# A change to a kernel

A Trainium2 kernel in Tile. Each change is traced through the code before it is run; then its result is given, and at the end why.

## The inputs

From the reference program:

~~~python
D_MODEL = 2048
BATCH = 1
SEQ = 1024
DEPTH = 1
CTX_LEN = 256
GRID_W = 64
N_DIR = 2
D_MIX = D_MODEL
SSD_WIDTH = D_MIX // 2
GDN_WIDTH = D_MIX - SSD_WIDTH
SSD_HEAD_DIM = 64
SSD_HEADS = SSD_WIDTH // SSD_HEAD_DIM
SSD_GROUPS = 2
SSD_HEADS_PER_GROUP = SSD_HEADS // SSD_GROUPS
SSD_STATE = 128
SSD_CONV_DIM = SSD_WIDTH + 2 * SSD_GROUPS * SSD_STATE
GDN_HEAD_DIM = 128
GDN_HEADS = GDN_WIDTH // GDN_HEAD_DIM
GDN_CONV_DIM = 3 * GDN_WIDTH
CONV_K = 5
CHUNK = 128
EPS = 1e-6
OFF_XBC = D_MIX
OFF_DT = OFF_XBC + SSD_CONV_DIM
OFF_QKV = OFF_DT + N_DIR * SSD_HEADS
OFF_BETA = OFF_QKV + GDN_CONV_DIM
OFF_ALPHA = OFF_BETA + N_DIR * GDN_HEADS
IN_DIM = OFF_ALPHA + N_DIR * GDN_HEADS
kernel_name = 'hybrid_ssd_gdn_prefix_dit'
_drawn_inputs = setup_inputs
def setup_inputs(seed: int = 0) -> dict:
    key = jax.random.key(seed)
    ks = jax.random.split(key, 20)
    f32 = jnp.float32
    def nrm(k, shape, s):
        return jax.random.normal(k, shape, f32) * s
    return {
        'x': nrm(ks[0], (BATCH, SEQ, D_MODEL), 1.0),
        'c': nrm(ks[1], (BATCH, D_MODEL), 1.0),
        'ctx': nrm(ks[2], (BATCH, CTX_LEN, D_MODEL), 1.0),
        'c_ctx': nrm(ks[3], (D_MODEL,), 1.0),
        'w_ada': nrm(ks[4], (DEPTH, D_MODEL, 3 * D_MODEL), 0.5 * D_MODEL ** -0.5),
        'b_ada': nrm(ks[5], (DEPTH, 3 * D_MODEL), 0.01),
        'pre_norm_w': 1.0 + nrm(ks[6], (DEPTH, D_MODEL), 0.05),
        'post_norm_w': 1.0 + nrm(ks[7], (DEPTH, D_MODEL), 0.05),
        'w_in': nrm(ks[8], (DEPTH, D_MODEL, IN_DIM), D_MODEL ** -0.5),
        'conv_ssd_w': nrm(ks[9], (DEPTH, CONV_K, SSD_CONV_DIM), CONV_K ** -0.5),
        'conv_ssd_b': nrm(ks[10], (DEPTH, SSD_CONV_DIM), 0.02),
        'conv_gdn_w': nrm(ks[11], (DEPTH, CONV_K, GDN_CONV_DIM), CONV_K ** -0.5),
        'ssd_a_log': jnp.log(jax.random.uniform(ks[12], (DEPTH, N_DIR, SSD_HEADS), f32, 1.0, 16.0)),
        'ssd_dt_bias': _dt_bias_init(ks[13], (DEPTH, N_DIR, SSD_HEADS)),
        'ssd_d': 1.0 + nrm(ks[14], (DEPTH, SSD_HEADS), 0.1),
        'ssd_norm_w': 1.0 + nrm(ks[15], (DEPTH, SSD_WIDTH), 0.05),
        'gdn_a_log': jnp.log(jax.random.uniform(ks[16], (DEPTH, N_DIR, GDN_HEADS), f32, 1.0, 16.0)),
        'gdn_dt_bias': _dt_bias_init(ks[17], (DEPTH, N_DIR, GDN_HEADS)),
        'gdn_norm_w': 1.0 + nrm(ks[18], (DEPTH, GDN_HEAD_DIM), 0.05),
        'w_out': nrm(ks[19], (DEPTH, D_MIX, D_MODEL), D_MIX ** -0.5),
    }
def setup_inputs(seed=0):
    import zlib
    import numpy as np
    out = dict(_drawn_inputs(seed))
    spreads = {}
    factors = {'ctx': 5.364,
     'c_ctx': 7.95,
     'b_ada': 4.902,
     'post_norm_w': 3.73,
     'conv_ssd_b': 7.994,
     'ssd_d': 4.766,
     'ssd_norm_w': 4.248,
     'gdn_norm_w': 7.333}
    for name, (base, spread) in spreads.items():
        noise = np.random.default_rng([zlib.crc32(name.encode()), seed]).standard_normal(out[name].shape)
        drawn = base * np.exp(spread * noise) if base else spread * noise
        out[name] = jnp.asarray(drawn.astype(out[name].dtype))
    for name, factor in factors.items():
        out[name] = (out[name] * factor).astype(out[name].dtype)
    return out
~~~

## The kernel

This version passes the check below. Parts that the changes do not touch are left out, as marked.

~~~python
from contextlib import ExitStack
import concourse.bass as bass
import concourse.tile as tile
from concourse import mybir
from concourse._compat import with_exitstack
F32 = mybir.dt.float32
F32R = mybir.dt.float32r
F16 = mybir.dt.float16
I32 = mybir.dt.int32
AF = mybir.ActivationFunctionType
ALU = mybir.AluOpType
P = 128
DM = 2048
KB = DM // P
KH = KB // 2
NL = 1024
NC = 256
T = NL + NC
NCH = T // P
NLC = NL // P
ROW = 64
EPS = 1e-6
NEG = -1.0e30
TOP = 2.0 ** 14
EXP_BITS = 0x7F800000
OFF_XBC = 2048
OFF_DT = 3584
OFF_QKV = 3616
OFF_BETA = 6688
class Layer:
    def __init__(self, ctx, tc, a, out):
        self.ctx, self.tc, self.nc, self.a, self.out = ctx, tc, tc.nc, a, out
        self.pool = lambda name, bufs=1, **kw: ctx.enter_context(tc.tile_pool(name=name, bufs=bufs, **kw))
        self.const = self.pool("const")
        self.psum = self.pool("psum", bufs=8, space=bass.MemoryType.PSUM)
        self.dram = self.pool("dram", space=bass.MemoryType.DRAM)
        self.ncopy = 0
    def ps(self, tag="m", bufs=6):
        return self.psum.tile([P, 512], F32, tag=tag, name="ps_" + tag, bufs=bufs)
    def psd(self):
        return self.ps("d", 2)
    def c(self, shape, name):
        return self.const.tile(shape, F32, tag=name, name=name)
    def transpose(self, out, in_):
        n = in_.shape[0]
        self.nc.tensor.transpose(out=out, in_=in_, identity=self.ident[:n, :n])
    def constants(self):
        nc = self.nc
        self.ident = self.c([P, P], "ident")
        self.ones = self.c([P, P], "ones")
        self.mask = self.st.tile([P, 2, P], F32, tag="mask", name="mask", bufs=1)
        self.mneg = self.c([P, 2, P], "mneg")
        nc.gpsimd.memset(self.ones, 1.0)
        nc.gpsimd.memset(self.ident, 0.0)
        nc.gpsimd.affine_select(out=self.ident, in_=self.ident, compare_op=ALU.not_equal, fill=1.0,
                                base=0, pattern=[[-1, P]], channel_multiplier=1)
        nc.gpsimd.memset(self.mneg, 0.0)
        for d, s in ((0, 1), (1, -1)):
            nc.gpsimd.affine_select(out=self.mask[:, d], in_=self.ones, compare_op=ALU.is_ge, fill=0.0,
                                    base=0, pattern=[[s, P]], channel_multiplier=-s)
            nc.gpsimd.affine_select(out=self.mneg[:, d], in_=self.mneg[:, d], compare_op=ALU.is_ge, fill=NEG,
                                    base=0, pattern=[[s, P]], channel_multiplier=-s)
        self.mhalf = self.c([P, 1], "mhalf")
        nc.gpsimd.memset(self.mhalf, -0.5)
        self.ysq = self.c([P, 9], "ysq")
        self.mone = self.c([P, 1], "mone")
        nc.gpsimd.memset(self.mone, -1.0)
        self.phalf = self.c([P, 1], "phalf")
        nc.gpsimd.memset(self.phalf, 0.5)
    def pow_(self, out, in_, e):
        n = in_.shape[-1]
        self.nc.gpsimd.tensor_tensor(out=out, in0=in_, in1=e.to_broadcast([P, n]), op=ALU.pow)
    def scale_of(self, pool, ssq, n=1):
        nc = self.nc
        pn = self.ps()
        for i in range(n):
            nc.tensor.matmul(out=pn[:, 0:1], lhsT=self.ones, rhs=ssq[:, i:i + 1], start=(i == 0), stop=(i == n - 1))
        t = pool.tile([P, 1], F32, tag="scl", name="scl", bufs=6)
        nc.vector.tensor_scalar(out=t, in0=pn[:, 0:1], scalar1=1e-30, scalar2=1e30, op0=ALU.max, op1=ALU.min)
        self.pow_(t, t, self.mhalf)
        nc.vector.tensor_scalar(out=t, in0=t, scalar1=TOP, scalar2=None, op0=ALU.mult)
        ti = t.bitcast(I32)
        nc.vector.tensor_scalar(out=ti, in0=ti, scalar1=EXP_BITS, scalar2=None, op0=ALU.bitwise_and)
        return t
    def inverse_of(self, pool, a, b):
        t = pool.tile([P, 1], F32, tag="inv", name="inv", bufs=6)
        self.nc.vector.tensor_tensor(out=t, in0=a, in1=b, op=ALU.mult)
        self.pow_(t, t, self.mone)
        return t
    def params(self):
        nc, a = self.nc, self.a
        ld = self.ctx_start.enter_context(self.tc.tile_pool(name="ld", bufs=1))
        r1 = ld.tile([112, P], F32, tag="r1", name="r1")
        r2 = ld.tile([81, P], F32, tag="r2", name="r2")
        r3 = ld.tile([120, P], F32, tag="r3", name="r3")
        rd = ld.tile([8, 2], F32, tag="rd", name="rd")
        rd2 = ld.tile([8, 2, 64], F32, tag="rd2", name="rd2")
        q = nc.sync.dma_start
        q(out=r1[0:16], in_=a["c"].rearrange("o (k p) -> (o k) p", p=P))
        q(out=r1[16:32], in_=a["c_ctx"].rearrange("(k p) -> k p", p=P))
        q(out=r1[32:80], in_=a["b_ada"].rearrange("o (k p) -> (o k) p", p=P))
        q(out=r1[80:96], in_=a["pre_norm_w"].rearrange("o (k p) -> (o k) p", p=P))
        q(out=r1[96:112], in_=a["post_norm_w"].rearrange("o (k p) -> (o k) p", p=P))
        q(out=r2[0:60], in_=a["conv_ssd_w"].rearrange("o t (k p) -> (o t k) p", p=P))
        q(out=r2[60:72], in_=a["conv_ssd_b"].rearrange("o (k p) -> (o k) p", p=P))
        q(out=r2[72:80], in_=a["ssd_norm_w"].rearrange("o (k p) -> (o k) p", p=P))
        q(out=r2[80:81], in_=a["gdn_norm_w"])
        q(out=r3, in_=a["conv_gdn_w"].rearrange("o t (k p) -> (o t k) p", p=P))
        q(out=rd, in_=a["ssd_d"].rearrange("o (b h) -> (o b) h", h=2))
        tn = ld.tile([32, P], F32, tag="tn", name="tn")
        nc.scalar.activation(out=tn, in_=r1[0:32], func=AF.Tanh, scale=0.5)
        nc.vector.scalar_tensor_tensor(out=tn, in0=tn, scalar=1.0, in1=r1[0:32], op0=ALU.add, op1=ALU.mult)
        nc.vector.tensor_scalar(out=r1[0:32], in0=tn, scalar1=0.5, scalar2=None, op0=ALU.mult)
        nc.vector.tensor_copy(out=rd2, in_=rd.unsqueeze(2).to_broadcast([8, 2, 64]))
        pt = self.ps()
        self.transpose(pt[:, 0:112], r1)
        self.transpose(pt[:, 112:193], r2)
        self.transpose(pt[:, 193:313], r3)
        self.transpose(pt[:, 313:321], rd2.rearrange("p a b -> p (a b)"))
        cols = self.c([P, 321], "cols")
        nc.vector.tensor_copy(out=cols, in_=pt[:, 0:321])
        cc = cols[:, 0:32].rearrange("p (j k) -> p k j", j=2)
        self.c4 = c4 = self.const.tile([P, KB, 4], F32R, tag="c4", name="c4")
        nc.vector.tensor_copy(out=c4[:, :, 0:2], in_=cc)
        nc.vector.tensor_tensor(out=c4[:, :, 2:4], in0=cc, in1=c4[:, :, 0:2].bitcast(F32), op=ALU.subtract)
        self.cw = ld.tile([P, KB, P], F32R, tag="cw", name="cw")
        nc.gpsimd.memset(self.cw.bitcast(F32), 0.0)
        nc.vector.tensor_copy(out=self.cw[:, :, 0:4], in_=c4.bitcast(F32))
        self.b_ada = cols[:, 32:80]
        self.pre_w = cols[:, 80:96]
        self.post_w = cols[:, 96:112]
        self.ssd_nw = cols[:, 184:192]
        self.gdn_nw = cols[:, 192:193]
        self.ssd_d = cols[:, 313:321]
        self.cw_ssd = self.c([P, 60], "cw_ssd")
        self.cb_ssd = self.c([P, 12], "cb_ssd")
        self.cw_gdn = self.c([P, 120], "cw_gdn")
        nc.vector.tensor_scalar(out=self.cw_ssd, in0=cols[:, 112:172], scalar1=0.5, scalar2=None, op0=ALU.mult)
        nc.vector.tensor_scalar(out=self.cb_ssd, in0=cols[:, 172:184], scalar1=0.5, scalar2=None, op0=ALU.mult)
        nc.vector.tensor_scalar(out=self.cw_gdn, in0=cols[:, 193:313], scalar1=0.5, scalar2=None, op0=ALU.mult)
    def start(self):
        nc, a = self.nc, self.a
        ld = self.st
        self.params()
        xs = ExitStack()
        xp = xs.enter_context(self.tc.tile_pool(name="xp", bufs=2))
        U = self.U = self.utp.tile([P, KB, T], F32, tag="u", name="u")
        U16 = U.bitcast(F16)
        self.u16 = [[U16[:, k, i * T:(i + 1) * T] for k in range(KB)] for i in range(2)]
        self.x_tiles(xp)
        self.sh = ld.tile([P, KB, 2], F32, tag="sh", name="sh", bufs=1)
        self.sc = ld.tile([P, KB, 2], F32, tag="sc", name="sc", bufs=1)
        zb = [8, 9, 10]
        wt = {m: self.w_raw(m * P, spare=(i > 0)) for i, m in enumerate(zb)}
        pz = {(m, h): self.psd() if i == 0 else self.ps() for i, m in enumerate(zb) for h in range(2)}
        for j2 in range(KB // 2):
            self.ada_block(ld, j2)
            for j in (2 * j2, 2 * j2 + 1):
                for m in zb:
                    for h in range(2):
                        nc.tensor.matmul(out=pz[m, h], lhsT=wt[m][j // KH][:, j % KH], rhs=U[:, j, h * 512:h * 512 + 512],
                                         start=(j == 0), stop=(j == KB - 1))
        for m in zb:
            for h in range(2):
                self.z_evac(m, h, pz[m, h], None)
        self.u_split(xp)
        xs.close()
    def u_split(self, ld):
        nc = self.nc
        ssq = ld.tile([P, 2], F32, tag="ssq", name="ssq", bufs=1)
        jk = ld.tile([P, KB * 2], F32, tag="jk", name="jk")
        for i, (src, f) in enumerate(((self.sc, (2.0 * DM) ** 0.5), (self.sh, 2.0 ** 0.5))):
            nc.scalar.activation(out=jk, in_=src.rearrange("p k s -> p (k s)"), func=AF.Square, scale=f * 1.01,
                                 accum_out=ssq[:, i:i + 1])
        self.us = self.c([P, 1], "us")
        nc.vector.tensor_copy(out=self.us, in_=self.scale_of(ld, ssq, 2))
        for k in range(KB):
            t = ld.tile([P, T], F32, tag="ut", name="ut", bufs=2)
            nc.vector.tensor_scalar(out=t, in0=self.U[:, k], scalar1=self.us, scalar2=None, op0=ALU.mult)
            nc.scalar.copy(out=self.u16[0][k], in_=t)
            nc.vector.tensor_tensor(out=self.u16[1][k], in0=t, in1=self.u16[0][k], op=ALU.subtract)
    def x_tiles(self, ld):
        nc, a = self.nc, self.a
        for t in range(NCH):
            src = a["x"][0, t * P:(t + 1) * P, :] if t < NLC else a["ctx"][0, (t - NLC) * P:(t - NLC + 1) * P, :]
            x = ld.tile([P, DM], F32, tag="x", name="x")
            nc.sync.dma_start(out=x, in_=src)
            ss = ld.tile([P, 4], F32, tag="ss", name="ss")
            r = ld.tile([P, 1], F32, tag="rx", name="rx")
            for g in range(4):
                jk = ld.tile([P, 512], F32, tag="jx", name="jx", bufs=1)
                nc.scalar.activation(out=jk, in_=x[:, g * 512:g * 512 + 512], func=AF.Square, accum_out=ss[:, g:g + 1])
            nc.vector.tensor_reduce(out=r, in_=ss, axis=mybir.AxisListType.X, op=ALU.add)
            nc.vector.tensor_scalar(out=r, in0=r, scalar1=1.0 / DM, scalar2=EPS, op0=ALU.mult, op1=ALU.add)
            self.pow_(r, r, self.mhalf)
            nc.vector.tensor_scalar(out=x, in0=x, scalar1=r, scalar2=None, op0=ALU.mult)
            for g in range(4):
                pt = self.ps()
                for i in range(4):
                    k = 4 * g + i
                    self.transpose(pt[:, i * P:(i + 1) * P], x[:, k * P:(k + 1) * P])
                o = self.U[:, 4 * g:4 * g + 4, t * P:(t + 1) * P]
                (nc.scalar.copy if g % 2 else nc.vector.tensor_copy)(out=o, in_=pt.rearrange("p (k t) -> p k t", t=P))
    def ada_cols(self, ld, col, n, lhsT, ps):
        nc = self.nc
        KQ = 4
        for kh in range(KB // KQ):
            w = ld.tile([P, KQ, n], F32, tag="wa", name="wa", bufs=3)
            nc.sync.dma_start(out=w, in_=self.a["w_ada"][0, kh * KQ * P:(kh + 1) * KQ * P, col:col + n]
                              .rearrange("(k p) n -> p k n", p=P))
            hi = ld.tile([P, KQ, n], F32R, tag="wah", name="wah", bufs=2)
            lo = ld.tile([P, KQ, n], F32R, tag="wal", name="wal", bufs=2)
            nc.scalar.copy(out=hi, in_=w)
            nc.vector.tensor_tensor(out=lo, in0=w, in1=hi.bitcast(F32), op=ALU.subtract)
            for k in range(KQ):
                for i, v in enumerate((hi, lo)):
                    for l in lhsT:
                        nc.tensor.matmul(out=ps[:, 0:n], lhsT=l(kh * KQ + k), rhs=v[:, k],
                                         start=(kh == 0 and k == 0 and i == 0 and l is lhsT[0]),
                                         stop=(kh == KB // KQ - 1 and k == KQ - 1 and i == 1 and l is lhsT[-1]))
    def gate_rows(self, ld):
        self.gate = self.dram.tile([4, DM], F32, tag="gate", name="gate")
        for g in range(8):
            pa = self.ps()
            self.ada_cols(ld, 2 * DM + g * 256, 256, [lambda k: self.cw[:, k]], pa)
            row = ld.tile([4, 2 * P], F32, tag="row", name="row")
            nc = self.nc
            nc.vector.tensor_copy(out=row, in_=pa[0:4, 0:2 * P])
            nc.sync.dma_start(out=self.gate[:, g * 256:(g + 1) * 256], in_=row)
    def ada_block(self, ld, j2):
        nc = self.nc
        pt = self.ps()
        for i in range(2):
            pa = self.ps()
            self.ada_cols(ld, (i * KB + 2 * j2) * P, 2 * P, [lambda k: self.cw[:, k]], pa)
            row = ld.tile([4, 2 * P], F32, tag="row", name="row")
            nc.vector.tensor_copy(out=row, in_=pa[0:4, 0:2 * P])
            for q in range(2):
                self.transpose(pt[:, (2 * q + i) * 4:(2 * q + i) * 4 + 4], row[:, q * P:(q + 1) * P])
        pc = ld.tile([P, 4, 4], F32, tag="pc", name="pc")
        nc.vector.tensor_copy(out=pc.rearrange("p a b -> p (a b)"), in_=pt[:, 0:16])
        for q in range(2):
            j = 2 * j2 + q
            sh, sc = self.sh[:, j], self.sc[:, j]
            nc.vector.scalar_tensor_tensor(out=sh, in0=pc[:, 2 * q, 0:2], scalar=self.b_ada[:, j:j + 1],
                                           in1=pc[:, 2 * q, 2:4], op0=ALU.add, op1=ALU.add)
            nc.vector.scalar_tensor_tensor(out=sc, in0=pc[:, 2 * q + 1, 0:2], scalar=self.b_ada[:, KB + j:KB + j + 1],
                                           in1=pc[:, 2 * q + 1, 2:4], op0=ALU.add, op1=ALU.add)
            nc.vector.tensor_scalar(out=sc, in0=sc, scalar1=1.0, scalar2=self.pre_w[:, j:j + 1],
                                    op0=ALU.add, op1=ALU.mult)
            for s, lo, n in ((0, 0, NL), (1, NL, NC)):
                u = self.U[:, j, lo:lo + n]
                nc.vector.tensor_scalar(out=u, in0=u, scalar1=sc[:, s:s + 1], scalar2=sh[:, s:s + 1],
                                        op0=ALU.mult, op1=ALU.add)
    def w_raw(self, col, n=P, spare=False):
        out = []
        for h in range(2):
            if spare:
                w = self.w16_tile().bitcast(F32).rearrange("p a k n -> p (a k n)").rearrange("p (k n) -> p k n", n=P)
            else:
                w = self.wp.tile([P, KH, P], F32, tag="w", name="w", bufs=3)
            w = w[:, :, 0:n]
            self.w_load(w, h, col, 0, n)
            out.append(w)
        return out
    def w_load(self, w, h, col, o, n):
        src = self.a["w_in"][0, h * KH * P:(h + 1) * KH * P, col:col + n]
        self.nc.sync.dma_start(out=w[:, :, o:o + n], in_=src.rearrange("(k p) n -> p k n", p=P))
    def w16_tile(self):
        return self.wp.tile([P, 2, KH, P], F16, tag="w16", name="w16", bufs=4)
    def split(self, w, n=P):
        nc = self.nc
        w16 = [self.w16_tile()[:, :, :, 0:n] for _ in range(2)]
        ssq = self.wp.tile([P, 2], F32, tag="wsq", name="wsq", bufs=4)
        for h in range(2):
            nc.scalar.activation(out=w16[h][:, 0], in_=w[h], func=AF.Square, accum_out=ssq[:, h:h + 1])
        t = self.scale_of(self.wp, ssq, 2)
        for h in range(2):
            nc.scalar.activation(out=w16[h][:, 0], in_=w[h], func=AF.Copy, scale=t)
            nc.vector.scalar_tensor_tensor(out=w16[h][:, 1], in0=w[h], scalar=t, in1=w16[h][:, 0],
                                           op0=ALU.mult, op1=ALU.subtract)
        return w16, self.inverse_of(self.wp, t, self.us)
    def w_pair(self, col):
        return self.split(self.w_raw(col))
    def products(self, ps, w16, k, lo, n):
        for i, (a, b) in enumerate(((0, 0), (0, 1), (1, 0))):
            self.nc.tensor.matmul(out=ps, lhsT=w16[k // KH][:, a, k % KH], rhs=self.u16[b][k][:, lo:lo + n],
                                  start=(k == 0 and i == 0), stop=(k == KB - 1 and i == 2))
    def group(self, w16, lo, n):
        ps = self.psd()[:, 0:n]
        for k in range(KB):
            self.products(ps, w16, k, lo, n)
        return ps
    def z_evac(self, m, h, ps, inv):
        nc = self.nc
        t = self.tmp.tile([P, 512], F32, tag="t", name="t")
        f = 0.5
        if inv is not None:
            f = self.wp.tile([P, 1], F32, tag="hinv", name="hinv", bufs=4)
            nc.vector.tensor_scalar(out=f, in0=inv, scalar1=0.5, scalar2=None, op0=ALU.mult)
        nc.scalar.activation(out=t, in_=ps, func=AF.Tanh, scale=f)
        nc.vector.scalar_tensor_tensor(out=t, in0=t, scalar=1.0, in1=ps, op0=ALU.add, op1=ALU.mult)
        nc.scalar.activation(out=t, in_=t, func=AF.Copy, scale=f)
        nc.sync.dma_start(out=self.zd[m][:, h * 512:h * 512 + 512], in_=t)
    def z_blocks(self, ms):
        wt = {m: self.w_pair(m * P) for m in ms}
        pz = {(m, h): self.psd() if i == 0 else self.ps() for i, m in enumerate(ms) for h in range(2)}
        for k in range(KB):
            for m in ms:
                for h in range(2):
                    self.products(pz[m, h], wt[m][0], k, h * 512, 512)
        for m in ms:
            for h in range(2):
                self.z_evac(m, h, pz[m, h], wt[m][1])
    def z_block(self, m):
        w, inv = self.w_pair(m * P)
        for h in range(2):
            self.z_evac(m, h, self.group(w, h * 512, 512), inv)
    def conv_block(self, col, taps, bias, ctx_too, pool=None):
        nc = self.nc
        w, inv = self.w_pair(col)
        tp = self.wp.tile([P, 5], F32, tag="taps", name="taps", bufs=4)
        nc.vector.tensor_scalar(out=tp, in0=taps, scalar1=inv, scalar2=None, op0=ALU.mult)
        taps = [tp[:, t:t + 1] for t in range(5)]
        d = (pool or self.cv).tile([P, T], F32, tag="cv", name="cv", bufs=1 if pool else 5)
        for lo, n, rl in ((0, 512, ROW), (512, 512, ROW)) + (((NL, NC, NC),) if ctx_too else ()):
            ps = self.group(w, lo, n)
            o = d[:, lo:lo + n]
            if bias is None:
                nc.scalar.activation(out=o, in_=ps, func=AF.Copy, scale=taps[2])
            else:
                nc.scalar.activation(out=o, in_=ps, func=AF.Identity, scale=taps[2], bias=bias)
            o3 = o.rearrange("p (r c) -> p r c", c=rl)
            p3 = ps.rearrange("p (r c) -> p r c", c=rl)
            for tap in (0, 1, 3, 4):
                s = tap - 2
                lo_o, hi_o = max(0, -s), rl - max(0, s)
                nc.vector.scalar_tensor_tensor(out=o3[:, :, lo_o:hi_o], in0=p3[:, :, lo_o + s:hi_o + s],
                                               scalar=taps[tap], in1=o3[:, :, lo_o:hi_o],
                                               op0=ALU.mult, op1=ALU.add)
            t = self.tmp.tile([P, 512], F32, tag="t", name="t")
            nc.scalar.activation(out=t[:, 0:n], in_=o, func=AF.Tanh)
            nc.vector.scalar_tensor_tensor(out=o, in0=t[:, 0:n], scalar=1.0, in1=o, op0=ALU.add, op1=ALU.mult)
        return d
    def ssd_block(self, b, ctx_too=True, pool=None):
        taps = self.cw_ssd[:, b::12]
        return self.conv_block(OFF_XBC + b * P, taps, self.cb_ssd[:, b:b + 1], ctx_too, pool)
    def gdn_block(self, b, ctx_too=True):
        taps = self.cw_gdn[:, b::24]
        return self.conv_block(OFF_QKV + b * P, taps, None, ctx_too)
    def gates(self):
        nc, a = self.nc, self.a
        st = ExitStack()
        ld = st.enter_context(self.tc.tile_pool(name="gt", bufs=1))
        t_ = lambda shape, name: ld.tile(shape, F32, tag=name, name=name)
        w = [self.wp.tile([P, KH, P], F32, tag="w", name="w", bufs=3)[:, :, 0:64] for _ in range(2)]
        for h in range(2):
            self.w_load(w[h], h, OFF_DT, 0, 32)
            self.w_load(w[h], h, OFF_BETA, 32, 32)
        w16, inv = self.split(w, 64)
        bias, neg = t_([P, 48], "bias"), t_([P, 48], "neg")
        for dst, s, g in ((bias, "ssd_dt_bias", "gdn_dt_bias"), (neg, "ssd_a_log", "gdn_a_log")):
            nc.sync.dma_start(out=dst[:, 0:32], in_=a[s].rearrange("o d h -> (o d h)").partition_broadcast(P))
            nc.sync.dma_start(out=dst[:, 32:48], in_=a[g].rearrange("o d h -> (o d h)").partition_broadcast(P))
        nc.scalar.activation(out=neg, in_=neg, func=AF.Exp)
        nc.vector.tensor_scalar(out=neg, in0=neg, scalar1=-1.0, scalar2=None, op0=ALU.mult)
        raw = t_([P, NCH, 64], "raw")
        for g, n in ((0, 8), (8, 2)):
            pt = self.ps()
            for i in range(n):
                c = g + i
                for k in range(KB):
                    for j, (x, y) in enumerate(((0, 0), (0, 1), (1, 0))):
                        nc.tensor.matmul(out=pt[:, i * 64:(i + 1) * 64], lhsT=self.u16[x][k][:, c * P:(c + 1) * P],
                                         rhs=w16[k // KH][:, y, k % KH], start=(k == 0 and j == 0), stop=(k == KB - 1 and j == 2))
            nc.vector.tensor_scalar(out=raw[:, g:g + n].rearrange("p c n -> p (c n)"), in0=pt[:, 0:n * 64],
                                    scalar1=inv, scalar2=None, op0=ALU.mult)
        self.beta = self.c([P, 16, NCH], "beta")
        be = t_([P, NCH, 16], "be")
        nc.scalar.activation(out=be, in_=raw[:, :, 32:48], func=AF.Tanh, scale=0.5)
        nc.vector.tensor_scalar(out=self.beta.rearrange("p h c -> p c h"), in0=be, scalar1=1.0, scalar2=0.5,
                                op0=ALU.add, op1=ALU.mult)
        N = NCH * 48
        x = t_([P, NCH, 48], "x")
        nc.vector.tensor_tensor(out=x[:, :, 0:32], in0=raw[:, :, 0:32],
                                in1=bias[:, 0:32].unsqueeze(1).to_broadcast([P, NCH, 32]), op=ALU.add)
        nc.vector.tensor_tensor(out=x[:, :, 32:48], in0=raw[:, :, 48:64],
                                in1=bias[:, 32:48].unsqueeze(1).to_broadcast([P, NCH, 16]), op=ALU.add)
        e, s, s2, p = (t_([P, NCH, 48], n) for n in ("e", "s", "s2", "p"))
        nc.scalar.activation(out=e, in_=x, func=AF.Abs)
        nc.scalar.activation(out=e, in_=e, func=AF.Exp, scale=-1.0)
        nc.vector.tensor_scalar(out=s, in0=e, scalar1=2.0, scalar2=None, op0=ALU.add)
        nc.vector.reciprocal(out=s, in_=s)
        nc.vector.tensor_tensor(out=s, in0=s, in1=e, op=ALU.mult)
        nc.vector.tensor_tensor(out=s2, in0=s, in1=s, op=ALU.mult)
        nc.vector.tensor_scalar(out=p, in0=s2, scalar1=2.0 / 15, scalar2=2.0 / 13, op0=ALU.mult, op1=ALU.add)
        for d in (11, 9, 7, 5, 3, 1):
            nc.vector.tensor_tensor(out=p, in0=p, in1=s2, op=ALU.mult)
            nc.vector.tensor_scalar(out=p, in0=p, scalar1=2.0 / d, scalar2=None, op0=ALU.add)
        nc.vector.tensor_tensor(out=p, in0=p, in1=s, op=ALU.mult)
        nc.vector.scalar_tensor_tensor(out=x, in0=x, scalar=0.0, in1=p, op0=ALU.max, op1=ALU.add)
        la = t_([P, NCH, 48], "la")
        nc.vector.tensor_tensor(out=la, in0=x, in1=neg.unsqueeze(1).to_broadcast([P, NCH, 48]), op=ALU.mult)
        self.gr = self.dram.tile([48, T], F32, tag="gr", name="gr")
        for d in range(2):
            rows = t_([48, T], f"rows{d}")
            for g, n in ((0, 4), (4, 4), (8, 2)):
                pt = self.ps()
                for i in range(n):
                    nc.tensor.matmul(out=pt[0:48, i * P:(i + 1) * P], lhsT=la[:, g + i], rhs=self.mask[:, d],
                                     start=True, stop=True)
                nc.scalar.copy(out=rows[:, g * P:(g + n) * P], in_=pt[0:48, 0:n * P])
            for lo in (16 * d, 32 + 8 * d):
                n = 16 if lo < 32 else 8
                nc.sync.dma_start(out=self.gr[lo:lo + n], in_=rows[lo:lo + n])
        pf, pb, pt = self.ps(), self.ps(), self.ps()
        for c in range(NCH):
            o = slice(c * 48, (c + 1) * 48)
            nc.tensor.matmul(out=pf[:, o], lhsT=self.mask[:, 0], rhs=la[:, c], start=True, stop=True)
            nc.tensor.matmul(out=pb[:, o], lhsT=self.mask[:, 1], rhs=la[:, c], start=True, stop=True)
            nc.tensor.matmul(out=pt[:, o], lhsT=self.ones, rhs=la[:, c], start=True, stop=True)
        G = self.G = self.c([P, 48, NCH], "G")
        for d, src in ((0, pf), (1, pb)):
            for lo, n in ((16 * d, 16), (32 + 8 * d, 8)):
                nc.vector.tensor_copy(out=G[:, lo:lo + n, :],
                                      in_=src[:, 0:480].rearrange("p (c j) -> p j c", j=48)[:, lo:lo + n, :])
        tot = pt[:, 0:480].rearrange("p (c j) -> p j c", j=48)
        self.eG = self.c([P, 48, NCH], "eG")
        wE = t_([P, 48, NCH], "wEt")
        self.wE = self.c([P, 16, NCH], "wE")
        self.cd = self.c([P, 48, NCH], "cd")
        self.dt = self.c([P, 32, NCH], "dt")
# ... lines 433 to 443 left out
    def gdn_prep(self, h, qT, kT, vT):
        nc, sp = self.nc, self.gp
        t_ = lambda shape, name, **kw: sp.tile(shape, F32, tag=name, name=name, **kw)
# ... lines 447 to 449 left out
        inv = t_([P, 20], "inv")
        pn = self.ps()
        for src, o, g, n in ((kT, 0, 0, 4), (kT, 0, 4, 4), (kT, 0, 8, 2), (qT, NCH, 0, 4), (qT, NCH, 4, 4)):
            sq = self.tmp.tile([P, 512], F32, tag="t", name="sq")
            nc.scalar.activation(out=sq[:, 0:n * P], in_=src[:, g * P:(g + n) * P], func=AF.Square)
            for c in range(n):
                nc.tensor.matmul(out=pn[:, o + g + c:o + g + c + 1], lhsT=sq[:, c * P:(c + 1) * P],
                                 rhs=self.ones[:, 0:1], start=True, stop=True)
        nc.vector.tensor_scalar(out=nrm[:, 0:18], in0=pn[:, 0:18], scalar1=EPS, scalar2=None, op0=ALU.add)
        self.pow_(inv[:, 0:18], nrm[:, 0:18], self.mhalf)
        kn = t_([P, NCH], "kn")
# ... lines 461 to 478 left out
        at = t_([P, 2, NLC, P], "attn")
        A = t_([P, 2, NCH, P], "A")
# ... lines 481 to 500 left out
    def invert(self, A):
        nc, sp = self.nc, self.gp
        t_ = lambda shape, name, **kw: sp.tile(shape, F32, tag=name, name=name, **kw)
        Q = 2 * NCH
        ft = t_([P, NCH, 32], "ft")
        d1 = self.dram.tile([Q, 4, 32, 32], F32, tag="d1", name="d1", bufs=2)
        d2 = self.dram.tile([Q, 4, 32, 32], F32, tag="d2", name="d2", bufs=2)
# ... lines 508 to 512 left out
        L = t_([4 * Q, 32, 32], "b4", bufs=2)
        X = t_([4 * Q, 32, 32], "b4", bufs=2)
# ... lines 515 to 545 left out
        B = lambda b: slice(32 * b, 32 * b + 32)
        pairs = [(0, 0, 1), (0, 2, 3), (1, 1, 0), (1, 3, 2)]
        D = (xt[:, f], xc[:, g])
        DT = (xc[:, f], xt[:, g])
# ... lines 550 to 564 left out
        H = lambda b: slice(64 * b, 64 * b + 64)
# ... lines 566 to 583 left out
    def gdn_chain(self, h, D):
        nc, sp = self.nc, self.gp
        t_ = lambda shape, name, **kw: sp.tile(shape, F32, tag=name, name=name, **kw)
        o = t_([P, NLC, P], "b4", bufs=2)
        S = [None, None]
# ... lines 589 to 635 left out
                    nc.tensor.matmul(out=po[:, 0:P], lhsT=D["at"][:, d, c], rhs=x, start=True, stop=True)
# ... lines 637 to 663 left out
    def ssd_quarter(self, Q, xT, BT, CT):
        nc, sp = self.nc, self.sp
        t_ = lambda shape, name, **kw: sp.tile(shape, F32, tag=name, name=name, **kw)
        R, PD = 4, 64
# ... lines 668 to 677 left out
        def xtok(c):
            px = self.ps()
            for b in range(2):
                self.transpose(px[:, b * P:(b + 1) * P], xT[b][:, c * P:(c + 1) * P])
            return h4(px[:, 0:2 * P])
# ... lines 683 to 695 left out
        def off(d, c, H):
            po = self.ps()
            nc.tensor.matmul(out=po[:, 0:R * PD], lhsT=CT[:, c * P:(c + 1) * P], rhs=H.rearrange("p r q -> p (r q)"),
                             start=True, stop=True)
            return po[:, 0:R * PD]
        H = None
        for i, c in enumerate([9, 8, 7, 6, 5, 4, 3, 2, 1, 0]):
# ... lines 703 to 705 left out
            if i < NCH - 1:
                H = state(1, c, xtok(c), H, i == 0)
        H = None
        for i, c in enumerate([8, 9, 0, 1, 2, 3, 4, 5, 6, 7]):
            px = xtok(c)
            if c < NLC:
                E = t_([P, 2, R, P], "E", bufs=2)
# ... lines 713 to 739 left out
            if i < NCH - 1:
                H = state(0, c, px, H, i == 0)
# ... lines 742 to 750 left out
    def ssd_norm(self, g):
        nc, sp = self.nc, self.sp
        t_ = lambda shape, name, **kw: sp.tile(shape, F32, tag=name, name=name, **kw)
        for hf in range(2):
            s = slice(hf * 512, hf * 512 + 512)
            y = t_([P, 4, 512], "yg")
            for b in range(4):
                z = self.tmp.tile([P, 512], F32, tag="t", name="z")
# ... lines 759 to 763 left out
            for b in range(4):
                nc.scalar.activation(out=sq[b], in_=y[:, b], func=AF.Square)
            pn = self.ps()
            for c in range(4):
                for b in range(4):
                    nc.tensor.matmul(out=pn[:, c:c + 1], lhsT=sq[b][:, c * P:(c + 1) * P], rhs=self.ones[:, 0:1],
                                     start=(b == 0), stop=(b == 3))
            rs = t_([P, 4], "rs")
            nc.vector.tensor_scalar(out=rs, in0=pn[:, 0:4], scalar1=1.0 / 512, scalar2=EPS, op0=ALU.mult, op1=ALU.add)
            self.pow_(rs, rs, self.mhalf)
            pb = self.ps()
# ... lines 775 to 782 left out
    def finish(self):
        nc, a, tc = self.nc, self.a, self.tc
        st = ExitStack()
        fp = st.enter_context(tc.tile_pool(name="fin", bufs=1))
        t_ = lambda shape, name, **kw: fp.tile(shape, F32, tag=name, name=name, **kw)
# ... lines 788 to 801 left out
        for k in order:
            y16[k] = fp.tile([P, 2, NL], F16, tag=f"y{k}", name=f"y{k}")
# ... lines 804 to 812 left out
        NG = 8
        W = DM // NG
        for g in range(NG):
            w16 = [fp.tile([P, 2, KH, W], F16, tag="wo16", name="wo16", bufs=3) for _ in range(2)]
# ... lines 817 to 851 left out
    def build(self):
        tc = self.tc
        self.zd = [self.dram.tile([P, NL], F32, tag=f"zd{m}", name=f"zd{m}") for m in range(16)]
        self.yd = [self.dram.tile([P, NL], F32, tag=f"yd{m}", name=f"yd{m}") for m in range(16)]
        self.yr = [self.dram.tile([P, NL], F32, tag=f"yr{m}", name=f"yr{m}") for m in range(8)]
        main = ExitStack()
        pool = lambda name, bufs: main.enter_context(tc.tile_pool(name=name, bufs=bufs))
        self.utp = pool("ut", 1)
        self.wp = pool("wp", 2)
        self.tmp = pool("tmp", 2)
        self.ctx_start = ExitStack()
        self.st = self.ctx_start.enter_context(tc.tile_pool(name="st", bufs=2))
# ... lines 864 to 872 left out
        with tc.tile_pool(name="gp", bufs=1) as self.gp:
# ... lines 874 to 878 left out
        with tc.tile_pool(name="sp", bufs=1) as self.sp:
            for g in range(2):
                BT = self.ssd_block(8 + g)
                CT = self.ssd_block(10 + g, ctx_too=False, pool=self.sp)
# ... lines 883 to 892 left out
def hybrid_layer_kernel(ctx, tc, a, out):
    Layer(ctx, tc, a, out).build()
_INS = ['x', 'c', 'ctx', 'c_ctx', 'w_ada', 'b_ada', 'pre_norm_w', 'post_norm_w', 'w_in', 'conv_ssd_w', 'conv_ssd_b',
        'conv_gdn_w', 'ssd_a_log', 'ssd_dt_bias', 'ssd_d', 'ssd_norm_w', 'gdn_a_log', 'gdn_dt_bias', 'gdn_norm_w',
        'w_out']
def kernel(**inputs):
# ... lines 899 to 904 left out
    for name in _INS:
        v = _np.ascontiguousarray(inputs[name])
        arrays[f"in_{name}_dram"] = v
        args[name] = nc.dram_tensor(f"in_{name}_dram", v.shape, mybir.dt.from_np(v.dtype), kind="ExternalInput").ap()
    out = nc.dram_tensor("out_0_dram", (1, NL, DM), F32, kind="ExternalOutput").ap()
# ... lines 910 to 914 left out
~~~

## The check

Each version is built for the chip and then run in the instruction-level simulator with its race detector on. The run must end, and the outputs must be finite and agree with the reference within bounds. A version can fail by a data race, a semaphore race, a deadlock, NaN or inf, wrong values, a read of memory that it has not written, or a refusal by the build. The simulator fills memory that was never written with NaN and refuses most reads of bytes that still belong to an earlier tile. Tile gives a tile its slot at its first write; tiles of one tag take their slots in the order in which the code first writes them, while other ready work may be reordered; a deadlock over slots is found when the kernel is built. The race detector takes semaphore waits and drains, with what follows from them, as order. Queue order serves between TensorE's matmuls and transposes, except in the row-tile case below; on another engine it does not order a compute instruction's write after an earlier compute instruction's read, whatever the distance. It also counts as data races, when nothing orders them, two engines on one PSUM bank and 32-partition quadrant, reads included; two matmuls from different row tiles of one tiling mode into one bank and quadrant; and two Pool instructions in which different Q7 cores both read or both write the same 16 partitions, the cores being counted from each operand's start partition. A wait on an engine's compute instruction covers its earlier compute instructions. Most reads of SBUF or PSUM bytes last written under another tensor's name are refused, padding included.

## Change 1, to the kernel above

~~~diff
--- before.py
+++ after.py
@@ -35,7 +35,7 @@
         self.psum = self.pool("psum", bufs=8, space=bass.MemoryType.PSUM)
         self.dram = self.pool("dram", space=bass.MemoryType.DRAM)
         self.ncopy = 0
-    def ps(self, tag="m", bufs=6):
+    def ps(self, tag="m", bufs=5):
         return self.psum.tile([P, 512], F32, tag=tag, name="ps_" + tag, bufs=bufs)
     def psd(self):
         return self.ps("d", 2)
@@ -72,7 +72,7 @@
         self.nc.gpsimd.tensor_tensor(out=out, in0=in_, in1=e.to_broadcast([P, n]), op=ALU.pow)
     def scale_of(self, pool, ssq, n=1):
         nc = self.nc
-        pn = self.ps()
+        pn = self.ps("s", 1)
         for i in range(n):
             nc.tensor.matmul(out=pn[:, 0:1], lhsT=self.ones, rhs=ssq[:, i:i + 1], start=(i == 0), stop=(i == n - 1))
         t = pool.tile([P, 1], F32, tag="scl", name="scl", bufs=6)
@@ -229,7 +229,7 @@
             nc.sync.dma_start(out=self.gate[:, g * 256:(g + 1) * 256], in_=row)
     def ada_block(self, ld, j2):
         nc = self.nc
-        pt = self.ps()
+        pt = self.ps("s", 1)
         for i in range(2):
             pa = self.ps()
             self.ada_cols(ld, (i * KB + 2 * j2) * P, 2 * P, [lambda k: self.cw[:, k]], pa)
~~~

### Trace

1. The hunks.
 - `def ps(self, tag="m", bufs=5)`: tag "m" of the PSUM pool falls from 6 slots to 5.
 - `scale_of`: `pn` moves from tag "m" to a new tag "s" with 1 slot.
 - `ada_block`: `pt` moves from tag "m" to that same "s" slot. Shapes and indices stay.

2. Is there space? Each tile is `[P, 512]` F32, 2048 bytes per partition, which is one bank. Before: m 6 + d 2 = 8. After: m 5 + d 2 + s 1 = 8. The Trainium skill's PSUM page gives 8 banks of 2 KiB per partition, so the total is exactly full and fits.

3. Does `start` fit in five "m" slots? `pz` takes `self.psd()` for i == 0, so m=8 holds both "d" banks. m=9 and m=10 with h=0,1 hold four "m" banks from j=0 to their `z_evac`. First trip, j2=0: pa(i=0) is written by `ada_cols`, copied to `row` and freed. pa(i=1) does the same. Then the four `pz` tiles are first written at j=0, so 4 of 5 are held. Trip j2=1: pa(0) takes the fifth slot, is freed by the copy `row <- pa[0:4, 0:2 * P]`, and pa(1) takes it again. Trip j2=7 is the same. The peak is 5 of 5.

4. Can `pt` in "s" and `pa` in "m" block each other? `pt` is first written by the transpose after pa(0)'s copy, and stays held until `pc` is copied after pa(1)'s transposes. While held it needs one "m" slot for pa(1). The only other "m" holders are pa(0), whose sole reader is the `row` copy already made, and the four `pz`. The fifth slot therefore frees without waiting for `pt`. No cycle forms; `row` in `st` has two slots, enough for both i.

5. Who shares the single "s" slot? In `ada_block` no `scale_of` is called: `ada_cols` contains only copies, subtracts and matmuls. In `start`, `w_raw` does not call `split`. The "s" order is eight `pt` tiles, then `pn` from `u_split`, then `pn` of later `scale_of` calls. Each `pn` is written by up to two matmuls and read once by `tensor_scalar(out=t, in0=pn[:, 0:1] ...)`, and nothing else in `scale_of` takes PSUM while it is held. One slot serves them one after another.

6. Could `z_blocks` need more than five "m" banks? Its k loop keeps all `pz` open at once, 2·(len(ms)−1) in "m". With four blocks this would be 6, over the limit. How long can `ms` be? The call is in left-out lines of `build`. However, `wt = {m: self.w_pair(m * P) for m in ms}` keeps two `w16` tiles per block until the products, and the tag has `bufs=4`. Three blocks would have 6 such tiles for 4 slots. So len(ms) ≤ 2 is likely, giving two "d" and at most two "m" banks.

7. `x_tiles` holds one `pt` per g until its copy; `params` holds one. `gates` at its widest has `pf, pb, pt = self.ps(), self.ps(), self.ps()`, three, while the earlier row tiles drain through `nc.scalar.copy`. Its `split` now uses "s". `gate_rows` holds one `pa`. `conv_block` uses `psd` for groups and "s" for its scale. `gdn_prep` shows `pn`, `ssd_norm` shows `pn` and `pb`, and `ssd_quarter` shows `px` and `po`, all below five as printed. The full counts in `gdn_chain`, `invert`, `state`, `ssd_quarter` and `finish` lie partly in left-out lines and are not guessed.

8. Are bytes read from the "s" bank always written? In `ada_block` the starts (2q+i)·4 for q,i in 0..1 are 0, 4, 8 and 12, each 4 wide, so `pt[:, 0:16]` is covered. `pn[:, 0:1]` is covered by the first matmul with start=True, which clears the bank's bits and overwrites. The transposes accumulate nothing.

9. Does reuse race? A `pn` matmul into the bank after a Vector read of the previous tile crosses engines. Slot release depends on all accessors of the old tile, so Tile orders it. Within `pt`, TensorE writes precede the Vector read through the tracked dependency. "s" is a bank of its own, so its Vector reads do not meet matmuls into "m" or "d".

10. Weighing: the riskiest place is pa(1) in `ada_block` with four `pz` banks open and `pt` held, exactly 5 of 5. It is closed by moving `pt` out of "m" and by the `row` copy that frees pa(0). Values do not change. What remains is a hidden peak of six "m" tiles in left-out code. The forecast is that the kernel passes.

Verdict before the run: it passes the check (chance of passing: 88 in 100).

### Result

The version passed the check.

## Why change 1 passed

A near version deadlocked:

~~~text
DeadlockException: Deadlock detected!
Tile w16_1896 (needed by I-1899, InstActivation from kernel.py::276) is waiting for a slot of tag 'w16' (without tag= or offset=, a tile's tag is its name) of pool 'wp' (bufs=4); all of that tag's slots are held by w16_593, w16_595, w16_597, w16_599.
Tile w_1894 (needed by I-1895, InstDMACopy from kernel.py::268) is waiting for a slot of tag 'w' (without tag= or offset=, a tile's tag is its name) of pool 'wp' (bufs=3); all of that tag's slots are held by w_1892, w_589, w_591.
[cut]
~~~

From that version to this one:

~~~diff
--- before.py
+++ after.py
@@ -230,5 +230,5 @@
     def ada_block(self, ld, j2):
         nc = self.nc
-        pt = self.ps()
+        pt = self.ps("s", 1)
         for i in range(2):
             pa = self.ps()
~~~

The tightest place is `ada_block` inside `start`. From the first products at j=0 until `z_evac`, the blocks m=9 and m=10 hold four "m" banks through `pz`, and `bufs=5` leaves one. In each later trip `pa` of i=0 takes it and frees it at the `row` copy, and `pa` of i=1 then needs it. `pt` is already written by the i=0 transposes and lives until `pc` is copied, after the i=1 transposes. `pt = self.ps("s", 1)` keeps it out of "m", so the demand is four plus one.

With `pt = self.ps()` the near version needs six of five from j2=1: `pt` holds the last bank, the second `pa` waits for it, and `pt` waits for transposes of that `pa`'s row. The printed message shows the consequence. The four `w16` slots held by w16_593 to w16_599 and the `w` slots of w_589 and w_591 are likely the weights of `zb`, four spare halves and two plain ones, which the stalled matmuls never release. Later loads and the activation in `split` then wait. The PSUM line itself is not in the printed part; the cycle follows from the code and Tile's slot rule.

On a chip. No chip run of this version is shown, and a pass in the simulator leaves that open.

The trace in hindsight. The cause was reached rightly. Steps 3 and 4 decide it: four `pz` banks plus one `pa` make 5 of 5, with `pt` apart in "s". Recounted: banks 5+2+1 = 8; eight `pt` tiles; columns 0, 4, 8 and 12, each 4 wide; `z_blocks` with three blocks would have 6 `w16` tiles for 4 slots. No step of it fails. Step 6 rested on an inference about the unprinted call of `z_blocks`, and step 7 left the peaks in `gdn_chain`, `invert`, `state`, `ssd_quarter` and `finish` open. The pass settles that none of them deadlocks with five "m" slots.

To carry over. When a PSUM tag loses a slot, count the accumulators held across a loop plus every tile live at once inside its body. A tile written before and after another tile's allocation counts together with that tile, unless it has its own tag.
